# A change to a kernel

A Trainium2 kernel in Tile. Each change is traced through the code before it is run; then its result is given, and at the end why.

## The inputs

From the reference program:

~~~python
D_MODEL = 1024
BATCH = 1
SEQ = 256
DEPTH = 2
HEAD_DIM = 64
H_SB = 4
H_FOX = 4
H_MLA = 4
H_DIL = 4
N_HEADS_OUT = H_SB + H_FOX + H_MLA + H_DIL
D_MIX = N_HEADS_OUT * HEAD_DIM
Q_BLOCK = 128
ROPE_THETA = 10000.0
MLA_Q_LORA = 256
MLA_KV_LORA = 128
MLA_NOPE = 64
MLA_ROPE = 32
MLA_V = HEAD_DIM
DIL_BRANCHES = ((128, 1), (512, 4), (2048, 16))
N_BR = len(DIL_BRANCHES)
N_SB = 3 * H_SB * HEAD_DIM
N_FOX = 3 * H_FOX * HEAD_DIM + H_FOX
N_MLA = MLA_Q_LORA + MLA_KV_LORA + MLA_ROPE
N_DIL = 3 * N_BR * H_DIL * HEAD_DIM
N_IN = N_SB + N_FOX + N_MLA + N_DIL
N_GROUPS = 4
EXPERTS_PER_GROUP = 4
N_EXPERTS = N_GROUPS * EXPERTS_PER_GROUP
TOP_K = 2
D_EXPERT = 512
MOE_BLOCK = 256
LN_EPS = 1e-5
RMS_EPS = 1e-6
D_FF = ((8 * D_MODEL // 3 + 127) // 128) * 128
FFN_HALF = 0.5
N_SUB = 3
ML_HEADS = 4
ML_QK = D_MODEL // 2
ML_V = D_MODEL
ML_DK = ML_QK // ML_HEADS
ML_DV = ML_V // ML_HEADS
ML_CHUNK = 64
ML_IN = 2 * ML_QK + 2 * ML_V + 2 * ML_HEADS
MB_EXPAND = 2
MB_GROUPS = 4
def setup_inputs(seed=0):
    out = dict(first_inputs(seed))
    for name, value in second_inputs(seed + 1).items():
        if name != "x":
            out[name + "_2"] = value
    return out
def setup_inputs(seed=0):
    import zlib
    import numpy as np
    out = dict(_drawn_inputs(seed))
    spreads = {}
    factors = {'b_forget': 3.361,
     'g_cq': 7.152,
     'g_ckv': 5.346,
     'g_head': 4.293,
     'b_group': 8.0,
     'b_expert': 8.0,
     'mb_conv_b_2': 8.0,
     'mb_D_2': 3.714}
    for name, (base, spread) in spreads.items():
        noise = np.random.default_rng([zlib.crc32(name.encode()), seed]).standard_normal(out[name].shape)
        drawn = base * np.exp(spread * noise) if base else spread * noise
        out[name] = __import__('jax').numpy.asarray(drawn.astype(out[name].dtype))
    for name, factor in factors.items():
        out[name] = (out[name] * factor).astype(out[name].dtype)
    return out
~~~

## The kernel

This version passes the check below. Parts that the changes do not touch are left out, as marked.

~~~python
import math
from collections import deque
from contextlib import ExitStack
import numpy as np
import ml_dtypes
import concourse.bass as bass
import concourse.tile as tile
from concourse import mybir
F32 = mybir.dt.float32
F32R = mybir.dt.float32r
BF16 = mybir.dt.bfloat16
I32 = mybir.dt.int32
AF = mybir.ActivationFunctionType
OP = mybir.AluOpType
AX = mybir.AxisListType
PSUM = bass.MemoryType.PSUM
P = 128
NEG = -1e30
D = 1024
KT = 8
DFF = 2816
# ... lines 22 to 27 stand in the diff
LN_EPS = 1e-5
EPS = 1e-6
def _consts():
    i = np.arange(P)
    f, fo = [], {}
    def addf(name, a):
        a = np.asarray(a, np.float32).reshape(P, -1)
        fo[name] = (sum(x.shape[1] for x in f), a.shape[1])
        f.append(a)
# ... lines 37 to 39 left out
    addf("triu1", np.concatenate([triu, np.ones((P, P))], 1))
    addf("ntriu1", -np.concatenate([triu, np.ones((P, P))], 1))
    addf("iota4m", np.broadcast_to(np.arange(4) - 4.0, (P, 4)))
    addf("iota16m", np.broadcast_to(np.arange(16) - 16.0, (P, 16)))
    addf("iota", np.broadcast_to(np.arange(128.0), (P, 128)))
    pos = np.arange(256, dtype=np.float32)
    for name, half in (("dil", 32), ("mla", 16)):
        inv = np.float32(10000.0) ** (-np.arange(half, dtype=np.float32) / np.float32(half))
        ang = pos[:, None] * inv.astype(np.float32)[None, :]
        c, s = np.cos(ang), np.sin(ang)
        cc = np.concatenate([c, c], 1).reshape(2, P, 2 * half).transpose(1, 0, 2)
        ss = np.concatenate([-s, s], 1).reshape(2, P, 2 * half).transpose(1, 0, 2)
# ... lines 52 to 57 left out
    def addb(name, a):
        a = np.asarray(a, np.float32).reshape(P, -1)
        bo[name] = (sum(x.shape[1] for x in b), a.shape[1])
        b.append(a)
# ... lines 62 to 69 left out
    addb("striu", (i[:, None] < i[None, :]))
    addb("ones", np.ones((P, P)))
# ... lines 72 to 74 left out
class Bank:
    def __init__(self, k, t):
        self.k, self.t, self.started = k, t, False
    def mm(self, out, lhsT, rhs, stop=False):
        self.k.nc.tensor.matmul(out, lhsT, rhs, start=not self.started, stop=stop)
        self.started = True
    def add(self, out, lhsT, rhs):
        self.k.nc.tensor.matmul(out, lhsT, rhs, start=False, stop=True, skip_group_check=True)
    def mm3(self, out, l, r, stop=False):
        self.mm(out, l[0], r[0])
        self.mm(out, l[1], r[0])
        self.mm(out, l[0], r[1], stop)
class K:
    def __init__(self, ctx, tc, A):
        self.tc, self.nc, self.A = tc, tc.nc, A
# ... lines 90 to 92 left out
        self.cp = pool("cp", bufs=1)
        self.sm = pool("sm", bufs=8)
        self.up = pool("up", bufs=1)
        self.free = {UNIT: deque("u%d" % i for i in range(N_UNIT)), HALF: deque("h%d" % i for i in range(N_HALF))}
        self.held = {}
# ... lines 98 to 103 left out
        self.X = [None, None]
# ... lines 105 to 110 left out
        self.F = lambda n: cf[:, _FO[n][0]:_FO[n][0] + _FO[n][1]]
        self.B = lambda n: cb[:, _BO[n][0]:_BO[n][0] + _BO[n][1]]
        self.ones, self.negones = self.F("triu1")[:, P:], self.F("ntriu1")[:, P:]
# ... lines 114 to 118 left out
    def take(self, shape, name, dt=F32):
        n = math.prod(shape)
        size = HALF if n <= HALF else UNIT
        tag = self.free[size].popleft()
        v = self.up.tile([P, size], dt, name=name, tag=tag)[:, :n]
        if len(shape) == 2:
            v = v.rearrange("p (a b) -> p a b", a=shape[0])
        elif len(shape) == 3:
            v = v.rearrange("p (a b c) -> p a b c", a=shape[0], b=shape[1])
        self.held[id(v)] = (v, size, tag)
        return v
    def give(self, *vs):
        for v in vs:
            if isinstance(v, (list, tuple)):
                self.give(*v)
            elif id(v) in self.held:
                _, size, tag = self.held.pop(id(v))
                self.free[size].append(tag)
    def mm(self, out, lhsT, rhs, start=True, stop=True):
        self.nc.tensor.matmul(out, lhsT, rhs, start=start, stop=stop)
    def tr(self, out, in_):
        n = in_.shape[0]
        self.nc.tensor.transpose(out, in_, self.ident[:n, :n])
    def bank(self, pool, tag, name="ps"):
        return pool.tile([P, 512], F32, name=name, tag=tag)
    def ps_mm(self):
        return self.bank(self.pmm, "mm")
    def ps_tr(self):
        return self.bank(self.ptr, "tr")
    def ps_acc(self):
        return self.bank(self.pacc, "acc")
# ... lines 150 to 153 left out
    def small(self, n, dt=F32, tag=None, bufs=8):
        return self.sm.tile([P, n], dt, name="sm%d" % n, tag=tag or "sm%d" % n, bufs=bufs)
    def copy(self, out, in_, eng=None):
        if eng is None:
            self.evq ^= 1
            eng = "v" if self.evq else "s"
        (self.nc.vector.tensor_copy if eng == "v" else self.nc.scalar.copy)(out, in_)
    def rstd(self, ss, scale, eps, n=1):
# ... lines 162 to 176 left out
    def load_w(self, src, kt, n):
        h0 = min(kt, 1024 // n)
        while kt % h0:
            h0 -= 1
        src = src.rearrange("(k p) n -> p k n", p=P)
        def piece(k0):
            w = self.take([h0, n], "w")
            self.nc.sync.dma_start(w, src[:, k0:k0 + h0])
            return w
        return [(k0, h0, lambda k0=k0: piece(k0)) for k0 in range(0, kt, h0)]
    def split(self, k0, h, load, scale=None):
# ... lines 188 to 209 left out
    def xk(self, xT, k, t=None):
        s = slice(0, 256) if t is None else slice(t * P, (t + 1) * P)
        return [x[k // 4][:, k % 4, s] for x in xT]
    def rows_t(self, sp, xT, out, t, first=True, last=True):
        kt = sp[-1][0] + sp[-1][1]
        for k0, h, hi, lo in sp:
            for k in range(h):
                self.mm3(out, self.xk(xT, k0 + k, t), (hi[:, k], lo[:, k]), first and k0 + k == 0, last and k0 + k == kt - 1)
    def dense_rows(self, w, xT, outs):
        kt = w[-1][0] + w[-1][1]
        for k0, h, hi, lo in self.pieces(w):
# ... lines 221 to 223 left out
    def acc_t(self, sp, xT, acc, t, first=True, last=True):
        kb, ke = sp[0][0], sp[-1][0] + sp[-1][1]
        for k0, h, hi, lo in sp:
            for k in range(h):
                for n in range(2):
                    ns = slice(n * 512, (n + 1) * 512)
                    self.mm3(acc[t][n], self.xk(xT, k0 + k, t), (hi[:, k, ns], lo[:, k, ns]), first and k0 + k == kb, last and k0 + k == ke - 1)
    def dense_cols(self, w, blocks, xT):
        kt = w[-1][0] + w[-1][1]
        last = {id(b): i for i, (b, *_) in enumerate(blocks)}
        for k0, h, hi, lo in self.pieces(w):
# ... lines 235 to 237 left out
    def new_xT(self, kt=KT):
        return [[self.take([4, 256], n, F32R) for _ in range(0, kt, 4)] for n in ("xTh", "xTl")]
    def make_xT(self, rows, t, xT, kt=KT, r=None, k0=0, mod=None, bank=None):
        nc = self.nc
        d = self.ident if r is None else self.diag(r)
        for g in range(0, kt, 4):
# ... lines 244 to 253 left out
            if mod is not None:
                src = self.take([4, P], "xTm")
                for j in range(m):
# ... lines 257 to 259 left out
                    else:
                        nc.scalar.activation(src[:, j], ps[:, j], AF.Identity, bias=b, scale=a)
                ps = src[:, :m]
            nc.scalar.copy(h, ps)
            nc.vector.tensor_sub(l, ps, h.bitcast(F32))
            if mod is not None:
                self.give(src)
    def load_params(self):
        nc, A, cp = self.nc, self.A, self.cp
# ... lines 269 to 288 left out
        cols = cp.tile([P, 128 + 96 + 144], F32, name="cols")
        ps = self.ps_tr()
        self.tr(ps[:, :128], r1)
        self.tr(ps[:, 128:224], r2[:96])
        nc.vector.tensor_scalar(cols[:, :48], ps[:, :48], D ** 0.5, None, OP.mult)
        nc.vector.tensor_copy(cols[:, 48:224], ps[:, 48:224])
        ps = self.ps_tr()
        for l in range(2):
            r = self.take([P], "r3")
            nc.sync.dma_start(r[:72], A["ada_b_2"][l].rearrange("(k p) -> k p", p=P))
            self.tr(ps[:, l * 72:(l + 1) * 72], r[:72])
            self.give(r)
        nc.vector.tensor_copy(cols[:, 224:368], ps[:, :144])
        self.cv["ada_b"] = (224, 144)
# ... lines 303 to 309 stand in the diff
            ("b_forget", 8, A["b_forget"].rearrange("l h -> (l h)")),
            ("b_gate", 8, A["ml_b_gate_2"].rearrange("l h -> (l h)")),
# ... lines 312 to 333 stand in the diff
    def rowv(self, name, i=0, n=None):
        o, m = self.rv[name]
        return self.rows[:, o + i:o + i + (n or m - i)]
    def bcast(self, ap):
        b = self.take([D], "bc")
        self.nc.sync.dma_start(b, ap.unsqueeze(0).to_broadcast([P, D]))
        return b
    def log1p_exp(self, pairs):
# ... lines 342 to 344 left out
        with self.tc.issue_after(i.ins):
            for o, _ in pairs:
                i = act(o, o, AF.Exp, scale=-1.0)
        with self.tc.issue_after(i.ins):
            for o, _ in pairs:
                act(o, o, AF.Ln, bias=1.0)
    def mixing(self, l, xT, done):
        nc, A = self.nc, self.A
        V = nc.vector
        win = A["w_in"][l]
        ts = [slice(0, P), slice(P, 256)]
        take, give = self.take, self.give
# ... lines 357 to 369 left out
        def evac_z(dst, ps, scale):
            for s in range(2):
                nc.scalar.mul(dst[64 * s:64 * s + 64, s::2, :], ps[64 * s:64 * s + 64], scale)
# ... lines 373 to 375 left out
        def rope(dst, src, t, hn, half, tab):
            n = 2 * half
            c = self.F("cos_" + tab)[:, t * n:(t + 1) * n]
# ... lines 379 to 386 left out
        def softmax_pv(ss, vs, t, hs, hb, po, pov):
# ... lines 388 to 395 left out
            for i, s in enumerate(ss):
# ... lines 397 to 400 left out
                pt = self.ps_tr()
# ... lines 402 to 411 left out
        def attend(scores, vs, h0, n=1):
# ... lines 413 to 445 left out
        def mla_low():
# ... lines 447 to 457 left out
        def mla_norm():
            if self.cols is None:
                self.load_params()
            for t in range(2):
# ... lines 462 to 470 left out
                pt = self.ps_tr().rearrange("p (j q) -> p j q", j=4)
# ... lines 472 to 476 left out
        def sb_qk():
# ... lines 478 to 494 left out
        def sb_v_fox_q():
# ... lines 496 to 499 left out
        def fox_kv():
# ... lines 501 to 503 left out
        def sb_attention():
            sqT, skT, lf = self.sqT, self.skT, self.lf
            k0, k1 = [Bank(self, self.ps_acc()) for _ in range(2)], Bank(self, self.ps_acc())
# ... lines 507 to 534 left out
            ws = []
# ... lines 536 to 549 left out
        def mla_up():
            self.qmT, self.kmT, self.vm = z4("qmT"), z4("kmT"), vrows()
            for t in range(2):
# ... lines 553 to 566 left out
                for src, dst, sc in ((q, self.qmT, 96.0 ** -0.5), (k, self.kmT, None)):
                    pt = self.ps_tr().rearrange("p (j q) -> p j q", j=4)
# ... lines 569 to 584 left out
        def fox_attention():
            def scores(bks, ss, t, hs, hb):
                nk = P * (t + 1)
                bk, s = bks[0], ss[0]
# ... lines 589 to 600 left out
        def dil_qk(c):
# ... lines 602 to 608 left out
            for t in range(2):
                r = t2("dr")
                rope(r.rearrange("p (h d) -> p h d", h=8), ps[t].rearrange("p (h d) -> p h d", h=8), t, 8, 32, "dil")
                pt = self.ps_tr().rearrange("p (j q) -> p j q", j=4)
# ... lines 613 to 621 left out
        def dil_v(c):
            if c == 0:
                self.dv = [vrows() for _ in range(3)]
            n = 256 if c else 512
            w = self.load_w(win[:, 3492 + 512 * c:3492 + 512 * c + n], KT, n)
            ps = [self.ps_mm()[:, :n] for _ in range(2)]
            self.dense_rows(w, xT, ps)
            for t in range(2):
                for i in range(n // 256):
                    nc.scalar.copy(self.dv[2 * c + i][:, t, :, :64], heads(ps[t][:, i * 256:(i + 1) * 256]))
        def dil_attention():
            def scores(bks, ss, t, hs, hb):
                nk = P * (t + 1)
                for i in range(3):
                    for j in range(hb):
                        bks[i].mm(ss[i][:, j], self.dq[i][:, hs + j, ts[t]], self.dk[i][:, (hs + j) // 2, :nk])
                    msk = self.B("dil")[:, i * 256 + 256 - nk:i * 256 + 256]
                    bks[i].mm(ss[i], self.identb, msk[:, None, :].to_broadcast([P, hb, nk]), True)
            yield from attend(scores, self.dv, 12, 3)
            give(self.dq, self.dk, self.dv)
            yield
        def project(h0):
            sp = self.splits(self.load_w(A["w_out"][l][64 * h0:64 * h0 + 256], 2, D), self.col("g_head", 8 * l + h0 // 2, 2))
            for t in range(2):
                for n in range(2):
                    p = self.ps_mm()
                    for k, _, hi, lo in sp:
                        ns = slice(n * 512, (n + 1) * 512)
                        self.mm3(p, self.xk(oT, h0 // 2 + k, t), (hi[:, 0, ns], lo[:, 0, ns]), k == 0, k == 1)
                    x = self.X[t][:, n * 512:(n + 1) * 512]
                    if t in added:
                        V.tensor_add(x, x, p)
                    else:
                        V.scalar_tensor_tensor(x, x, ALPHA, p, OP.mult, OP.add)
# ... lines 656 to 659 left out
                    done(t)
                if t == 0:
                    yield
            if added[1] == 4:
                give(oT)
            yield
# ... lines 666 to 672 stand in the diff
            elif c in dense:
                dense[c]()
            elif c in "012":
                dil_qk(int(c))
            elif c in "34":
                dil_v(int(c) - 3)
            else:
                give(xT)
    def mixed(self, w, xT, rv, bv, outs_v, c0, bc, outs_c):
        kt = w[-1][0] + w[-1][1]
        for k0, h, hi, lo in self.pieces(w):
            for k in range(h):
                kk = k0 + k
                for b in range(2):
                    c = c0 + b * P
# ... lines 688 to 697 stand in the diff
        for n in range(2):
            nc.vector.bn_stats(st[:, 6 * n:6 * n + 6], s[:, n * 512:(n + 1) * 512])
# ... lines 700 to 836 stand in the diff
            return h
        def down(p, h):
            pt = self.ps_tr()
            for j in range(4):
                self.tr(pt[:, j * P:(j + 1) * P], h[:, j * P:(j + 1) * P])
# ... lines 842 to 851 stand in the diff
                give(w)
            give(hT)
            for n in range(2):
# ... lines 855 to 904 stand in the diff
                    V.tensor_mul(tm2, oh, pos[:, t])
                    V.tensor_reduce(pe, tm2, AX.X, OP.add)
# ... lines 907 to 925 stand in the diff
                    for k0, hh, load in w:
                        wt = load()
                        for k in range(hh):
                            self.mm(ps, xo[:, k0 + k], wt[:, k], k0 + k == 0, k0 + k == KT - 1)
                        self.give(wt)
                    hp.append(ps)
                self.give(xo)
                h = self.take([512], "ho")
                nc.scalar.activation(h, hp[0], AF.Silu)
                V.tensor_mul(h, h, hp[1])
                pt = self.ps_tr()
                for j in range(4):
                    self.tr(pt[:, j * P:(j + 1) * P], h[:, j * P:(j + 1) * P])
                self.give(h)
# ... lines 940 to 962 stand in the diff
                key, it = self.ada_its[0]
                self.tc.cur_priority += LATE
                next(it)
                self.tc.cur_priority -= LATE
                if key in self.mods:
# ... lines 968 to 970 left out
    def ada_steps(self, key):
        nc, A = self.nc, self.A
        i, s = divmod(key, 3)
        ca = self.cact
        cols = self.cp.tile([P, 24], F32, name="modc", tag="modc%d" % key)
        def sums(c, acc):
            ps = self.ps_tr()
            for j in range(4):
                self.mm(ps[:, j:j + 1], acc[:, j * P:(j + 1) * P], self.ones[:, 0:1])
            self.give(acc)
# ... lines 981 to 985 left out
            elif c >= 4:
                nc.vector.tensor_scalar(o, o, (1.0 if s == 1 else 0.5) * D ** 0.5, None, OP.mult)
        prev = None
        for c in range(7):
            if prev is not None:
                sums(c - 1, prev)
            if c < 6:
                c0 = s * 3 * D + c * 512
                src = A["ada_w_2"][i][:, c0:c0 + 512].rearrange("(k p) n -> p k n", p=P)
                prev = self.take([512], "adac")
                for k0 in range(0, KT, 2):
                    wt = self.take([2, 512], "adaw")
                    nc.sync.dma_start(wt, src[:, k0:k0 + 2])
                    for k in range(2):
                        cc = ca[:, k0 + k:k0 + k + 1]
                        if k0 + k == 0:
                            nc.vector.tensor_scalar(prev, wt[:, k], cc, None, OP.mult)
                        else:
                            nc.vector.scalar_tensor_tensor(prev, wt[:, k], cc, prev, OP.mult, OP.add)
                    self.give(wt)
# ... lines 1006 to 1022 left out
        ss = self.small(2, tag="ss2")
# ... lines 1024 to 1030 left out
        self.make_xT(self.X[t], t, xT, r=r, mod=(mod[:, :8], mod[:, 8:16]), bank=self.ps_tr if t else self.ps_mm)
# ... lines 1032 to 1045 left out
    def ffn(self, xT, i, j, done):
        nc, A = self.nc, self.A
        w1, w3, w2 = A["ffn_w1_2"][i, j], A["ffn_w3_2"][i, j], A["ffn_w2_2"][i, j]
        acc = self.new_acc()
# ... lines 1050 to 1077 left out
        def up(c):
            n = chunks[c][1]
            ps = [self.ps_mm()[:, :n] for _ in range(2)]
            self.dense_rows(W1(c), xT, ps)
            g = [silu(p, n) for p in ps]
            ps = [self.ps_mm()[:, :n] for _ in range(2)]
            self.dense_rows(W3(c), xT, ps)
            gT = new_gT()
            for t in range(2):
                gate(g[t], ps[t], n, t, gT)
            return gT
        def down(c, gT):
            for sp in self.pieces(W2(c)):
                for t in range(2):
                    self.acc_t([sp], gT, acc, t, c == 0 and sp[0] == 0, False)
            self.give(gT)
# ... lines 1094 to 1113 left out
    def mlstm(self, xT, done):
        nc, A = self.nc, self.A
        V = nc.vector
        win = A["ml_w_in_2"][0]
        ts = [slice(0, P), slice(P, 256)]
        take, give = self.take, self.give
        T = lambda shape, name: self.sm.tile([P] + shape, F32, name=name, tag=name, bufs=1)
# ... lines 1121 to 1131 left out
        ps = [self.ps_mm()[:, :8] for _ in range(2)]
# ... lines 1133 to 1162 left out
        nc.scalar.activation(EM, EM, AF.Exp, scale=-1.0)
# ... lines 1164 to 1183 left out
        for h in range(4):
            bk = Bank(self, self.ps_acc())
# ... lines 1186 to 1213 left out
        hT = self.new_xT()
        sp = [self.splits(self.load_w(win[:, 2048 + c * 512:2560 + c * 512], KT, 512)) for c in range(2)]
        for t in range(2):
            for c in range(2):
                p = self.ps_mm()
                self.rows_t(sp[c], xT, p, t)
                og = take([512], "og")
# ... lines 1221 to 1227 left out
        acc = self.new_acc()
# ... lines 1229 to 1234 left out
    def mamba(self, xT, done):
        nc, A = self.nc, self.A
        V = nc.vector
        win = A["mb_w_in_2"][0]
        ts = [slice(0, P), slice(P, 256)]
        take, give = self.take, self.give
        T = lambda shape, name, bufs=1: self.sm.tile([P] + shape, F32, name=name, tag=name, bufs=bufs)
# ... lines 1242 to 1253 left out
        ps = [self.ps_mm()[:, :32] for _ in range(2)]
# ... lines 1255 to 1290 left out
        BT, CT = take([4, 256], "BT"), take([4, 256], "CT")
# ... lines 1292 to 1296 left out
        pt = self.ps_tr().rearrange("p (g n) -> p g n", g=4)
# ... lines 1298 to 1300 left out
        for t in range(2):
            pt = self.ps_tr().rearrange("p (g n) -> p g n", g=4)
# ... lines 1303 to 1306 left out
        def x_rows(g):
# ... lines 1308 to 1310 left out
            for t in range(2):
                pt = self.ps_tr()
# ... lines 1313 to 1374 left out
        for g in range(4):
            nxt = x_rows(g + 1) if g < 3 else None
            ys = scan(g, xr)
            if g:
                zs.append(z_rows(g))
            gate(g, ys, zs[g])
            xr = nxt
        give(CT, Br, CB, xT)
        acc = self.new_acc()
        w = self.load_w(A["mb_w_out_2"][0], 2 * KT, D)
        for sp in self.pieces(w[:KT], self.col("mb_norm")):
            for t in range(2):
                self.acc_t([sp], yT, acc, t, sp[0] == 0, False)
        sp = self.splits(w[KT:], self.col("mb_norm"))
        for t in range(2):
            self.acc_t(sp, yT, acc, t, False, True)
            if t:
                give(sp, yT)
            done(t, acc)
    def store_x(self, out):
        for t in range(2):
            self.nc.sync.dma_start(out[0, t * P:(t + 1) * P], self.X[t])
def emit(tc, A, out, upto=99, start=0):
    with ExitStack() as ctx:
# ... lines 1399 to 1402 left out
        def next_xT(n, t):
# ... lines 1404 to 1407 left out
            if n < 4:
                k.make_xT(k.X[t], t, box["xT"])
# ... lines 1410 to 1412 left out
        for m in host:
            if m < start:
                k.modulate([i for i in host[m] if i + 4 >= start])
                k.tick(99)
        for n in range(start, min(10, upto)):
            k.modulate(host.get(n, []))
            if n == start:
# ... lines 1420 to 1429 stand in the diff
            elif n < 4:
                k.moe(n // 2, lambda t, n=n: next_xT(n + 1, t))
            else:
                i, s = divmod(n - 4, 3)
                def sub_done(t, acc, n=n):
                    k.sub_post(acc, t)
                    next_xT(n + 1, t)
                    if n == 9:
                        nc = tc.nc
                        nc.sync.dma_start(out[0, t * P:(t + 1) * P], k.X[t])
# ... lines 1440 to 1445 left out
            k.tick(99)
        if min(10, upto) < 10:
            k.store_x(out)
_INS = ['x', 'w_in', 'b_forget', 'g_cq', 'g_ckv', 'w_uq', 'w_ukv', 'g_head', 'w_out', 'ln1_g', 'ln1_b', 'w_group',
        'b_group', 'w_expert', 'b_expert', 'w1', 'w3', 'w2', 'ln2_g', 'ln2_b', 'c_2', 'ada_w_2', 'ada_b_2',
# ... lines 1451 to 1453 left out
def kernel(**inputs):
# ... lines 1455 to 1457 left out
    arrays, A = {}, {}
    host = {n: np.ascontiguousarray(inputs[n]) for n in _INS}
    host["const_f"], host["const_b"] = _CF, _CB
    for name, a in host.items():
        arrays["in_%s_dram" % name] = a
        A[name] = nc.dram_tensor("in_%s_dram" % name, a.shape, mybir.dt.from_np(a.dtype), kind="ExternalInput").ap()
# ... lines 1464 to 1468 left out
~~~

## The check

Each version is built for the chip and then run in the instruction-level simulator with its race detector on. The run must end, and the outputs must be finite and agree with the reference within bounds. A version can fail by a data race, a semaphore race, a deadlock, NaN or inf, wrong values, a read of memory that it has not written, or a refusal by the build. The simulator fills memory that was never written with NaN and refuses most reads of bytes that still belong to an earlier tile. Tile gives a tile its slot at its first write; tiles of one tag take their slots in the order in which the code first writes them, while other ready work may be reordered; a deadlock over slots is found when the kernel is built. The race detector takes semaphore waits and drains, with what follows from them, as order. Queue order serves between TensorE's matmuls and transposes, except in the row-tile case below; on another engine it does not order a compute instruction's write after an earlier compute instruction's read, whatever the distance. It also counts as data races, when nothing orders them, two engines on one PSUM bank and 32-partition quadrant, reads included; two matmuls from different row tiles of one tiling mode into one bank and quadrant; and two Pool instructions in which different Q7 cores both read or both write the same 16 partitions, the cores being counted from each operand's start partition. A wait on an engine's compute instruction covers its earlier compute instructions. Most reads of SBUF or PSUM bytes last written under another tensor's name are refused, padding included.

## Change 1, to the kernel above

~~~diff
--- before.py
+++ after.py
@@ -22,6 +22,8 @@
 ALPHA = (2.0 * 2) ** 0.25
 UNIT, HALF = 1028, 520
 LATE = 100
+KEEP = 14
+OVER_AT = 7
 XORDER = [6, 7, 0, 1, 2, 3, 4, 5]
 MIXORDER = "0l1n234DqDtvDdtukdtSStsFsxtFtFMfMfmMm"
 N_UNIT, N_HALF = 36, 16
@@ -303,7 +305,7 @@
         self.cols = cols
         self.cact = cp.tile([P, 8], F32, name="cact")
         nc.scalar.activation(self.cact, self.col("c"), AF.Silu)
-        row = self.take([112], "row")
+        row = self.take([152], "row")
         o = 0
         self.rv = {}
         for name, n, ap in (
@@ -312,22 +314,24 @@
             ("dt_bias", 32, A["mb_dt_bias_2"].rearrange("l h -> (l h)")),
             ("A_log", 32, A["mb_A_log_2"].rearrange("l h -> (l h)")),
             ("mb_D", 32, A["mb_D_2"].rearrange("l h -> (l h)")),
+            ("route0", 4, A["b_group"][0]),
+            ("", 16, A["b_expert"][0]),
+            ("route1", 4, A["b_group"][1]),
+            ("", 16, A["b_expert"][1]),
         ):
             nc.sync.dma_start(row[0:1, o:o + n], ap.unsqueeze(0))
             self.rv[name] = (o, n)
             o += n
-        rows = cp.tile([P, 112], F32, name="rowsb")
+        rows = cp.tile([P, 152], F32, name="rowsb")
         nc.gpsimd.partition_broadcast(rows, row[0:1])
         self.rows = rows
         self.give(r1, r2, row)
         self.router = []
         for l in range(2):
             wr = cp.tile([P, KT, 20], F32, name="wr%d" % l)
-            br = cp.tile([20, 1], F32, name="br%d" % l)
             for a, b, n in ((0, 4, "group"), (4, 20, "expert")):
                 nc.sync.dma_start(wr[:, :, a:b], A["w_" + n][l].rearrange("(k p) n -> p k n", p=P))
-                nc.sync.dma_start(br[a:b], A["b_" + n][l].unsqueeze(1))
-            self.router.append((wr, br))
+            self.router.append(wr)
     def col(self, name, i=0, n=None):
         o, m = self.cv[name]
         return self.cols[:, o + i:o + i + (n or m - i)]
@@ -666,7 +670,8 @@
         added = {}
         steps = {"S": sb_attention(), "M": mla_attention(), "F": fox_attention(), "D": dil_attention(),
                  "s": project(0), "f": project(4), "m": project(8), "d": project(12)}
-        dense = {"l": mla_low, "q": sb_qk, "v": sb_v_fox_q, "k": fox_kv, "n": mla_norm, "u": mla_up, "t": self.tick}
+        dense = {"l": mla_low, "q": sb_qk, "v": sb_v_fox_q, "k": fox_kv, "n": mla_norm, "u": mla_up, "t": self.tick,
+                 "w": lambda: self.prefetch(KEEP)}
         for c in MIXORDER:
             if c in steps:
                 next(steps[c])
@@ -688,10 +693,6 @@
                     bc.mm3(outs_c[b], (hi[:, k, c:c + P], lo[:, k, c:c + P]), self.xk(xT, kk), kk == kt - 1 and b == 1)
                 for t in range(2):
                     bv.mm3(outs_v[t], self.xk(xT, kk, t), (hi[:, k, rv[0]:rv[1]], lo[:, k, rv[0]:rv[1]]), kk == kt - 1 and t == 1)
-    def residual(self, acc, t, out):
-        for n in range(2):
-            ns = slice(n * 512, (n + 1) * 512)
-            self.nc.vector.scalar_tensor_tensor(out[:, ns], self.X[t][:, ns], ALPHA, acc[t][n], OP.mult, OP.add)
     def layernorm(self, s, g, b):
         nc = self.nc
         st = self.small(12, tag="bns")
@@ -700,137 +701,133 @@
         mv = self.small(2, tag="bna")
         nc.vector.bn_aggr(mv, st)
         r = self.rstd(mv[:, 1:2], 1.0, LN_EPS)
-        nc.vector.scalar_tensor_tensor(s, s, mv[:, 0:1], g, OP.subtract, OP.mult)
-        nc.vector.scalar_tensor_tensor(s, s, r, b, OP.mult, OP.add)
+        for n in range(2):
+            ns = slice(n * 512, (n + 1) * 512)
+            nc.vector.scalar_tensor_tensor(s[:, ns], s[:, ns], mv[:, 0:1], g[:, ns], OP.subtract, OP.mult)
+        for n in range(2):
+            ns = slice(n * 512, (n + 1) * 512)
+            nc.vector.scalar_tensor_tensor(s[:, ns], s[:, ns], r, b[:, ns], OP.mult, OP.add)
+    def experts(self, l):
+        A = self.A
+        for p in range(8):
+            for name, kt, n in (("w1", KT, 512), ("w3", KT, 512), ("w2", 4, D)):
+                for pair in zip(*(self.load_w(A[name][l, 2 * p + c], kt, n) for c in range(2))):
+                    for _, _, load in pair:
+                        yield load()
+    def prefetch(self, keep):
+        while len(self.free[UNIT]) > keep:
+            self.ahead.append(next(self.stream))
+    def weight(self):
+        return self.ahead.popleft() if self.ahead else next(self.stream)
+    def route(self, l, t):
+        nc = self.nc
+        V = nc.vector
+        take, give = self.take, self.give
+        if t == 0:
+            T = lambda shape, name, dt=F32: self.sm.tile([P] + shape, dt, name=name, tag=name, bufs=1)
+            self.G, self.pos, self.Ab, self.Ds = T([2, 16], "G"), T([2, 16], "pos"), T([2, 16], "Ab", BF16), []
+        G, pos, Ab = self.G, self.pos, self.Ab
+        xT = [take([4, P], "xTf") for g in range(2)]
+        for g in range(2):
+            ps = self.ps_tr().rearrange("p (j q) -> p j q", j=4)
+            for j in range(4):
+                self.tr(ps[:, j], self.X[t][:, (4 * g + j) * P:(4 * g + j + 1) * P])
+            self.copy(xT[g], ps, "vs"[g])
+        pl = self.ps_tr()[:, :20]
+        for k in range(KT):
+            self.mm(pl, xT[k // 4][:, k % 4], self.router[l][:, k], k == 0, k == KT - 1)
+        give(xT)
+        sm = lambda n, name: self.small(n, tag="rt" + name, bufs=2)
+        L = sm(20, "L")
+        V.tensor_tensor(L, pl, self.rowv("route%d" % l, 0, 20), OP.add)
+        four = lambda a: a.rearrange("p (g e) -> p g e", e=4)
+        wide = lambda a: a[:, :, None].to_broadcast([P, a.shape[1], 4])
+        i4 = self.F("iota4m")[:, None, :]
+        def first_max(v, n, name):
+            m, oh, i = sm(n, name + "m"), sm(4 * n, name + "h"), sm(n, name + "i")
+            V.tensor_reduce(m, four(v), AX.X, OP.max)
+            V.tensor_tensor(four(oh), four(v), wide(m), OP.is_equal)
+            V.tensor_tensor(four(oh), four(oh), i4.to_broadcast([P, n, 4]), OP.mult)
+            V.tensor_reduce(i, four(oh), AX.X, OP.min)
+            V.tensor_tensor(four(oh), wide(i), i4.to_broadcast([P, n, 4]), OP.is_equal)
+            return m, oh
+        m1, oh1 = first_max(L, 5, "a")
+        og, oe1 = wide(oh1[:, 0:4]), oh1[:, 4:20]
+        e = sm(16, "e")
+        V.scalar_tensor_tensor(e, oe1, -3e38, L[:, 4:20], OP.mult, OP.add)
+        m2, oe2 = first_max(e, 4, "b")
+        As = sm(16, "As")
+        V.tensor_add(As, oe1, oe2)
+        V.tensor_tensor(four(As), four(As), og, OP.mult)
+        V.tensor_copy(Ab[:, t], As)
+        pr = self.ps_tr()[:, :16]
+        self.mm(pr, self.B("striu"), Ab[:, t], True, t == 0)
+        if t:
+            self.mm(pr, self.B("ones"), Ab[:, 0], False, True)
+        V.scalar_tensor_tensor(pos[:, t], pr, 1.0, As, OP.add, OP.mult)
+        V.tensor_scalar(pos[:, t], pos[:, t], -1.0, None, OP.add)
+        Ds = [take([8, 64], "Ds") for q in range(2)]
+        i64 = self.F("iota")[:, :64][:, None, :].to_broadcast([P, 8, 64])
+        for q in range(2):
+            V.tensor_tensor(Ds[q], i64, pos[:, t, 8 * q:8 * q + 8][:, :, None].to_broadcast([P, 8, 64]), OP.is_equal)
+        self.Ds.append(Ds)
+        ex, gd, sg, den, g1, g2, e2 = sm(4, "ex"), sm(4, "gd"), sm(1, "sg"), sm(4, "dn"), sm(4, "g1"), sm(4, "g2"), sm(16, "e2")
+        V.tensor_sub(ex, m2, m1[:, 1:5])
+        V.tensor_scalar(gd, L[:, 0:4], m1[:, 0:1], None, OP.subtract)
+        nc.scalar.activation(ex, ex, AF.Exp)
+        nc.scalar.activation(gd, gd, AF.Exp)
+        V.tensor_reduce(sg, gd, AX.X, OP.add)
+        V.tensor_scalar(den, ex, 1.0, sg, OP.add, OP.mult)
+        V.reciprocal(g1, den)
+        V.tensor_mul(g2, ex, g1)
+        V.tensor_tensor(four(e2), four(oe2), wide(g2), OP.mult)
+        V.tensor_tensor(four(oe1), four(oe1), wide(g1), OP.mult)
+        V.tensor_add(e2, e2, oe1)
+        V.tensor_tensor(G[:, t].rearrange("p (g e) -> p g e", e=4), four(e2), og, OP.mult)
     def moe(self, l, done):
         nc, A, tc = self.nc, self.A, self.tc
         V = nc.vector
-        ts = [slice(0, P), slice(P, 256)]
         take, give = self.take, self.give
         T = lambda shape, name, dt=F32: self.sm.tile([P] + shape, dt, name=name, tag=name, bufs=1)
-        G, pos, cnt, Ab = T([2, 16], "G"), T([2, 16], "pos"), T([16], "cnt"), T([2, 16], "Ab", BF16)
-        nj = self.sm.tile([1, 1], I32, name="nj", tag="nj", bufs=1)
-        wr, br = self.router[l]
-        xh, xl, Ds = [], [], []
-        i4 = self.F("iota4m")
-        i64 = self.F("iota")[:, :64][:, None, :].to_broadcast([P, 16, 64])
-        for t in range(2):
-            xT = take([KT, P], "xTf")
-            for g in range(2):
-                ps = self.ps_tr().rearrange("p (j q) -> p j q", j=4)
-                for j in range(4):
-                    self.tr(ps[:, j], self.X[t][:, (4 * g + j) * P:(4 * g + j + 1) * P])
-                self.copy(xT[:, 4 * g:4 * g + 4], ps)
-            pl = self.ps_mm()[:20, :P]
-            for k in range(KT):
-                self.mm(pl, wr[:, k], xT[:, k], k == 0, k == KT - 1)
-            lT_ = take([P], "lT")
-            lT = lT_[:20]
-            nc.scalar.activation(lT, pl, AF.Identity, bias=br)
-            pt = self.ps_tr()[:, :20]
-            self.tr(pt, lT)
-            give(xT, lT_)
-            L = self.small(20, tag="L", bufs=2)
-            V.tensor_copy(L, pt)
-            sm = lambda n, name: self.small(n, tag="rt" + name, bufs=2)
-            def first_max(v, name):
-                m, oh, i = sm(1, name + "m"), sm(4, name + "h"), sm(1, name + "i")
-                V.tensor_reduce(m, v, AX.X, OP.max)
-                V.scalar_tensor_tensor(oh, v, m, i4, OP.is_equal, OP.mult)
-                V.tensor_reduce(i, oh, AX.X, OP.min)
-                V.tensor_scalar(oh, i4, i, None, OP.is_equal)
-                return m, oh
-            gl, el = L[:, 0:4], L[:, 4:20].rearrange("p (g e) -> p g e", g=4)
-            gm, ohg = first_max(gl, "g")
-            sel = sm(16, "sel").rearrange("p (g e) -> p g e", g=4)
-            og = ohg[:, :, None].to_broadcast([P, 4, 4])
-            V.tensor_tensor(sel, el, og, OP.mult)
-            e4 = sm(4, "e4")
-            V.tensor_reduce(e4, sel.rearrange("p g e -> p e g"), AX.X, OP.add)
-            m1, oh1 = first_max(e4, "a")
-            V.scalar_tensor_tensor(e4, oh1, -3e38, e4, OP.mult, OP.add)
-            m2, oh2 = first_max(e4, "b")
-            a4 = sm(4, "a4")
-            V.tensor_add(a4, oh1, oh2)
-            As = sm(16, "As")
-            V.tensor_tensor(As.rearrange("p (g e) -> p g e", g=4), og, a4[:, None, :].to_broadcast([P, 4, 4]), OP.mult)
-            V.tensor_copy(Ab[:, t], As)
-            pr = self.ps_tr()[:, :16]
-            self.mm(pr, self.B("striu"), Ab[:, t], True, t == 0)
-            if t:
-                self.mm(pr, self.B("ones"), Ab[:, 0], False, True)
-            V.scalar_tensor_tensor(pos[:, t], pr, 1.0, As, OP.add, OP.mult)
-            V.tensor_scalar(pos[:, t], pos[:, t], -1.0, None, OP.add)
-            Ds.append(take([16, 64], "Ds", F32R))
-            V.tensor_tensor(Ds[t], i64, pos[:, t][:, :, None].to_broadcast([P, 16, 64]), OP.is_equal)
-            xh.append(take([D], "xh", F32R))
-            xl.append(take([D], "xl", F32R))
-            nc.scalar.copy(xh[t], self.X[t])
-            V.tensor_sub(xl[t], self.X[t], xh[t].bitcast(F32))
-            ex, gd, sg, den, g1, g2, e2 = sm(1, "ex"), sm(4, "gd"), sm(1, "sg"), sm(1, "dn"), sm(1, "g1"), sm(1, "g2"), sm(4, "e2")
-            V.tensor_sub(ex, m2, m1)
-            nc.scalar.activation(ex, ex, AF.Exp)
-            V.tensor_scalar(gd, gl, gm, None, OP.subtract)
-            nc.scalar.activation(gd, gd, AF.Exp)
-            V.tensor_reduce(sg, gd, AX.X, OP.add)
-            V.scalar_tensor_tensor(den, ex, 1.0, sg, OP.add, OP.mult)
-            V.reciprocal(g1, den)
-            V.tensor_mul(g2, ex, g1)
-            V.tensor_scalar(e2, oh2, g2, None, OP.mult)
-            V.scalar_tensor_tensor(e2, oh1, g1, e2, OP.mult, OP.add)
-            V.tensor_tensor(G[:, t].rearrange("p (g e) -> p g e", g=4), og, e2[:, None, :].to_broadcast([P, 4, 4]), OP.mult)
-        xe = []
-        for q in range(2):
-            ab = [[take([4, 256], "xe") for _ in range(2)] for _ in range(2)]
-            for k in range(KT):
-                ps = self.ps_mm()
-                n = 0
-                for t in range(2):
-                    for x in (xh, xl):
-                        self.mm(ps, x[t][:, k * P:(k + 1) * P], Ds[t][:, 8 * q:8 * q + 8].rearrange("p e s -> p (e s)"), n == 0, n == 3)
-                        n += 1
-                for h in range(2):
-                    self.copy(ab[h][k // 4][:, k % 4], ps[:, h * 256:(h + 1) * 256])
-            xe += ab
-        give(xh, xl)
-        CT = [take([8, P], "CT") for _ in range(2)]
-        for t in range(2):
-            for q in range(2):
+        G, pos, Ab, Ds = self.G, self.pos, self.Ab, self.Ds
+        CT = [[None, None], [None, None]]
+        def dispatch(q):
+            xe = [take([4, 256], "xe") for _ in range(2)]
+            for k in range(0, KT, 2):
+                bk = Bank(self, self.ps_mm())
+                for j in range(2):
+                    for t in range(2):
+                        bk.mm(bk.t[:, j * 256:(j + 1) * 256], self.X[t][:, (k + j) * P:(k + j + 1) * P],
+                              Ds[t][q // 2][:, q % 2 * 4:q % 2 * 4 + 4].rearrange("p e s -> p (e s)"), j == 1 and t == 1)
+                self.copy(xe[k // 4][:, k % 4:k % 4 + 2], bk.t.rearrange("p (j s) -> p j s", j=2))
+            return xe
+        def collect(q):
+            for t in range(2):
                 dg = take([8, 64], "dg")
-                V.tensor_tensor(dg, Ds[t][:, 8 * q:8 * q + 8].bitcast(F32), G[:, t, 8 * q:8 * q + 8][:, :, None].to_broadcast([P, 8, 64]), OP.mult)
+                V.tensor_tensor(dg, Ds[t][q], G[:, t, 8 * q:8 * q + 8][:, :, None].to_broadcast([P, 8, 64]), OP.mult)
+                give(Ds[t][q])
                 dgf = dg.rearrange("p e s -> p (e s)")
                 ps = self.ps_tr().rearrange("p (j q) -> p j q", j=4)
                 for j in range(4):
                     self.tr(ps[:, j], dgf[:, j * P:(j + 1) * P])
-                self.copy(CT[t][:, 4 * q:4 * q + 4], ps)
+                CT[t][q] = take([4, P], "CT")
+                self.copy(CT[t][q], ps)
                 give(dg)
-        give(Ds)
-        pr = self.ps_tr()[:, :16]
-        self.mm(pr, self.B("ones"), Ab[:, 0], True, False)
-        self.mm(pr, self.B("ones"), Ab[:, 1], False, True)
-        V.tensor_copy(cnt, pr)
-        f1, f2, n1 = self.small(16, tag="f16", bufs=2), self.small(16, tag="f16", bufs=2), self.small(1, tag="n1", bufs=2)
-        V.tensor_scalar(f1, cnt, 64.5, None, OP.is_gt)
-        V.scalar_tensor_tensor(f2, cnt, 192.5, f1, OP.is_gt, OP.add)
-        V.tensor_reduce(n1, f2, AX.X, OP.add)
-        V.tensor_copy(nj, n1[0:1])
         acc = [[self.ps_acc() for _ in range(2)] for _ in range(2)]
-        def up(p):
+        def up(p, xe):
             hp = []
-            for name in ("w1", "w3"):
-                ws = [self.load_w(A[name][l, 2 * p + c], KT, 512) for c in range(2)]
+            for _ in range(2):
                 ps = self.ps_mm()
-                for pair in zip(*ws):
-                    w = [load() for _, _, load in pair]
-                    for kk in range(pair[0][1]):
-                        k = pair[0][0] + kk
+                for k0 in range(0, KT, 2):
+                    w = [self.weight() for _ in range(2)]
+                    for k in (k0, k0 + 1):
                         for c in range(2):
                             s0 = (p % 2) * P + 64 * c
-                            self.mm(ps[64 * c:64 * c + 64], xe[p // 2][k // 4][:, k % 4, s0:s0 + 64], w[c][:, kk], k == 0, k == KT - 1)
+                            self.mm(ps[64 * c:64 * c + 64], xe[k // 4][:, k % 4, s0:s0 + 64], w[c][:, k - k0], k == 0, k == KT - 1)
                     give(w)
                 hp.append(ps)
             if p % 2:
-                give(xe[p // 2])
+                give(xe)
             h = take([512], "h")
             nc.scalar.activation(h, hp[0], AF.Silu)
             V.tensor_mul(h, h, hp[1])
@@ -842,10 +839,9 @@
             give(h)
             hT = take([4, P], "hT")
             V.tensor_copy(hT, pt.rearrange("p (j q) -> p j q", j=4))
-            ws = [self.load_w(A["w2"][l, 2 * p + c], 4, D) for c in range(2)]
             py = [self.ps_mm() for _ in range(2)]
-            for k, pair in enumerate(zip(*ws)):
-                w = [load() for _, _, load in pair]
+            for k in range(4):
+                w = [self.weight() for _ in range(2)]
                 for n in range(2):
                     for c in range(2):
                         self.mm(py[n][64 * c:64 * c + 64], hT[:, k, 64 * c:64 * c + 64], w[c][:, 0, n * 512:(n + 1) * 512], k == 0, k == 3)
@@ -855,50 +851,77 @@
                 y = take([512], "y")
                 self.copy(y, py[n])
                 for t in range(2):
-                    self.mm(acc[t][n], CT[t][:, p], y, p == 0, p == 7)
+                    self.mm(acc[t][n], CT[t][p // 4][:, p % 4], y, p == 0, p == 7)
                 give(y)
         for p in range(8):
-            down(p, up(p))
+            if p % 2 == 0:
+                xe = dispatch(p // 2)
+            h = up(p, xe)
+            if p == 0:
+                cnt, nj = T([16], "cnt"), self.sm.tile([1, 1], I32, name="nj", tag="nj", bufs=1)
+                pr = self.ps_tr()[:, :16]
+                self.mm(pr, self.B("ones"), Ab[:, 0], True, False)
+                self.mm(pr, self.B("ones"), Ab[:, 1], False, True)
+                V.tensor_copy(cnt, pr)
+                f1, f2, n1 = self.small(16, tag="f16", bufs=2), self.small(16, tag="f16", bufs=2), self.small(1, tag="n1", bufs=2)
+                V.tensor_scalar(f1, cnt, 64.5, None, OP.is_gt)
+                V.scalar_tensor_tensor(f2, cnt, 192.5, f1, OP.is_gt, OP.add)
+                V.tensor_reduce(n1, f2, AX.X, OP.add)
+                V.tensor_copy(nj, n1[0:1])
+                first = self.first_over(cnt)
+            if p % 4 == 0:
+                collect(p // 4)
+            down(p, h)
+            if p == OVER_AT:
+                ss = [take([D], "x") for t in range(2)]
+                for t in range(2):
+                    nc.scalar.mul(ss[t], self.X[t], ALPHA)
+                v = nc.values_load(nj, min_val=0, max_val=9)
+                e = nc.values_load(first[0], engines=[mybir.EngineType.SP], min_val=0, max_val=15)
+                with tc.If(v > 0):
+                    self.overflow(l, v, G, pos, cnt, first, e, ss)
         give(CT)
-        ss = [take([D], "x") for t in range(2)]
-        for t in range(2):
-            self.residual(acc, t, ss[t])
-        v = nc.values_load(nj, min_val=0, max_val=9)
-        with tc.If(v > 0):
-            self.overflow(l, v, G, pos, cnt, ss)
         gb = [self.bcast(A[n][l]) for n in ("ln2_g", "ln2_b")]
         for t in range(2):
+            for n in range(2):
+                s = ss[t][:, n * 512:(n + 1) * 512]
+                V.tensor_add(s, s, acc[t][n])
             self.layernorm(ss[t], *gb)
             give(self.X[t])
             self.X[t] = ss[t]
             if t:
                 give(gb)
             done(t)
-    def overflow(self, l, njobs, G, pos, cnt, ss):
+    def first_over(self, cnt, base=None):
+        V = self.nc.vector
+        oh, i1 = self.small(16, tag="ovoh", bufs=1), self.small(1, tag="ovi", bufs=1)
+        ei = self.sm.tile([1, 1], I32, name="ei", tag="ei", bufs=1)
+        i16 = self.F("iota16m")
+        if base is None:
+            V.scalar_tensor_tensor(oh, cnt, 64.5, i16, OP.is_gt, OP.mult)
+        else:
+            V.tensor_tensor(oh, cnt, base, OP.is_gt)
+            V.tensor_mul(oh, oh, i16)
+        V.tensor_reduce(i1, oh, AX.X, OP.min)
+        V.tensor_scalar(oh, i16, i1, None, OP.is_equal)
+        V.tensor_scalar(ei, i1[0:1], 16.0, 15.0, OP.add, OP.min)
+        return ei, oh
+    def overflow(self, l, njobs, G, pos, cnt, first, e, ss):
         nc, A, tc = self.nc, self.A, self.tc
         V = nc.vector
         ts = [slice(0, P), slice(P, 256)]
         with tc.tile_pool(name="ov%d" % l, bufs=1) as op:
-            t_ = lambda n, name, dt=F32: op.tile([P, n], dt, name=name)
+            t_ = lambda n, name, dt=F32: op.tile([P, n], dt, name=name, tag=name)
             base = t_(16, "base")
             V.memset(base, 64.0)
-            def job():
-                oh, i1 = t_(16, "oh"), t_(1, "i1")
-                i16 = self.F("iota16m")
-                V.tensor_tensor(oh, cnt, base, OP.is_gt)
-                V.tensor_mul(oh, oh, i16)
-                V.tensor_reduce(i1, oh, AX.X, OP.min)
-                V.tensor_scalar(oh, i16, i1, None, OP.is_equal)
-                ei = op.tile([1, 1], I32, name="ei")
-                V.tensor_scalar(ei, i1[0:1], 16.0, None, OP.add)
-                e = nc.values_load(ei, engines=[mybir.EngineType.SP], min_val=0, max_val=15)
+            def job(e, oh):
                 w1 = self.load_w(A["w1"][l, bass.ds(e, 1)].rearrange("a k n -> (a k) n"), KT, 512)
                 w3 = self.load_w(A["w3"][l, bass.ds(e, 1)].rearrange("a k n -> (a k) n"), KT, 512)
                 b1, tm = t_(1, "b1"), t_(16, "tm")
                 V.tensor_mul(tm, oh, base)
                 V.tensor_reduce(b1, tm, AX.X, OP.add)
                 V.scalar_tensor_tensor(base, oh, 128.0, base, OP.mult, OP.add)
-                cT = op.tile([P, 256], F32, name="cT")
+                cT = self.take([256], "cT")
                 Ds = []
                 for t in range(2):
                     pe, ge, tm2 = t_(1, "pe%d" % t), t_(1, "ge%d" % t), t_(16, "tm2%d" % t)
@@ -907,19 +930,23 @@
                     V.tensor_sub(pe, pe, b1)
                     V.tensor_mul(tm2, oh, G[:, t])
                     V.tensor_reduce(ge, tm2, AX.X, OP.add)
-                    Dt, dg = t_(P, "Dt%d" % t), t_(P, "dg%d" % t)
+                    Dt, dg = self.take([P], "Dt"), self.take([P], "dg")
                     V.tensor_scalar(Dt, self.F("iota"), pe, None, OP.is_equal)
                     V.tensor_scalar(dg, Dt, ge, None, OP.mult)
                     Ds.append(Dt)
                     pt = self.ps_tr()[:, :P]
                     self.tr(pt, dg)
                     V.tensor_copy(cT[:, ts[t]], pt)
+                    self.give(dg)
                 xo = self.take([KT, P], "xo")
-                for k in range(KT):
-                    ps = self.ps_tr()[:, :P]
-                    for t in range(2):
-                        self.mm(ps, self.X[t][:, k * P:(k + 1) * P], Ds[t], t == 0, t == 1)
-                    self.copy(xo[:, k], ps)
+                for g in range(2):
+                    bk = Bank(self, self.ps_tr())
+                    for j in range(4):
+                        k = 4 * g + j
+                        for t in range(2):
+                            bk.mm(bk.t[:, j * P:(j + 1) * P], self.X[t][:, k * P:(k + 1) * P], Ds[t], j == 3 and t == 1)
+                    self.copy(xo[:, 4 * g:4 * g + 4], bk.t.rearrange("p (j q) -> p j q", j=4))
+                self.give(Ds)
                 hp = []
                 for w in (w1, w3):
                     ps = self.ps_mm()
@@ -940,23 +967,26 @@
                 hT = self.take([4, P], "hTo")
                 V.tensor_copy(hT, pt.rearrange("p (j q) -> p j q", j=4))
                 w2 = self.load_w(A["w2"][l, bass.ds(e, 1)].rearrange("a k n -> (a k) n"), 4, D)
-                y = self.take([D], "yo")
-                w2 = [load() for _, _, load in w2]
+                y = [self.take([512], "yo") for _ in range(2)]
+                ps = [self.ps_mm() for _ in range(2)]
+                for k in range(4):
+                    wt = w2[k][2]()
+                    for n in range(2):
+                        self.mm(ps[n], hT[:, k], wt[:, 0, n * 512:(n + 1) * 512], k == 0, k == 3)
+                    self.give(wt)
                 for n in range(2):
-                    ns = slice(n * 512, (n + 1) * 512)
-                    ps = self.ps_mm()
-                    for k in range(4):
-                        self.mm(ps, hT[:, k], w2[k][:, 0, ns], k == 0, k == 3)
-                    self.copy(y[:, ns], ps)
+                    self.copy(y[n], ps[n])
                     for t in range(2):
-                        pa = self.ps_acc()
-                        self.mm(pa, cT[:, ts[t]], y[:, ns])
-                        V.tensor_add(ss[t][:, ns], ss[t][:, ns], pa)
-                self.give(y, hT, w2)
-            job()
+                        p = self.ps_mm()
+                        self.mm(p, cT[:, ts[t]], y[n])
+                        s = ss[t][:, n * 512:(n + 1) * 512]
+                        V.tensor_add(s, s, p)
+                self.give(y, hT, cT)
+            job(e, first[1])
             with tc.If(njobs > 1):
                 with tc.For_i(1, njobs, 1):
-                    job()
+                    ei, oh = self.first_over(cnt, base)
+                    job(nc.values_load(ei, engines=[mybir.EngineType.SP], min_val=0, max_val=15), oh)
     def tick(self, n=1):
         for _ in range(n):
             if self.ada_its:
@@ -1420,10 +1450,12 @@
                 for t in range(2):
                     next_xT(n, t)
             if n in (0, 2):
+                k.stream, k.ahead = k.experts(n // 2), deque()
                 def mix_done(t, n=n):
                     if t == 0:
                         box["gb"] = [k.bcast(A[v][n // 2]) for v in ("ln1_g", "ln1_b")]
                     k.layernorm(k.X[t], *box["gb"])
+                    k.route(n // 2, t)
                     if t:
                         k.give(box["gb"])
                 k.mixing(n // 2, box["xT"], mix_done)
~~~

### Trace

1. Hunks in order.
- Constants `KEEP`, `OVER_AT`.
- `row`/`rowsb` grow to 152 columns with four router-bias entries; `br` is removed.
- `dense` gains "w".
- `residual` is removed.
- `layernorm` works in halves.
- New `experts`, `prefetch`, `weight`, `route`: tags "rt*", HALF tiles `xTf` and `Ds`, banks "tr".
- `moe`: `dispatch` per four experts, `collect` per eight, streamed weights, the overflow block after p=7 with `acc` still live, `ss` from `nc.scalar.mul`.
- `first_over`; the `overflow` job with borrowed tiles and "mm" banks.
- `emit`: sets the stream, calls `route` in `mix_done`.

2. Bias row. Offsets are b_forget 0, b_gate 8, dt_bias 16, A_log 48, mb_D 80, route0 112, "" 116, route1 132, "" 136, ending at 152. `rowv("route1", 0, 20)` reads 132:152. Each column of `row[0:1]` is written by a DMA before the broadcast. `load_params` runs from "n" in MIXORDER, before `done`. Closed.

3. Is "w" ever run? MIXORDER is unchanged and contains no "w", so `prefetch` never runs. `ahead` stays empty and `weight()` always advances the generator.

4. Stream order. `load_w(…, 8, 512)` has h0=2, so four pieces; the generator yields (k0=0,c=0), (0,1), (2,0), … `up` takes two weights per k0 in 0,2,4,6 and reads `w[c][:, k-k0]`. w2 has h0=1, four pieces, and `down` takes two per k. Per p that is 8+8+8=24 on both sides, 192 in all. The pieces match.

5. Route arithmetic. `pl` is [128,20] with tokens on partitions: lhsT `xT[k//4][:, k%4]` is [128,128], rhs is [128,20]. `first_max(L,5)` views 5 groups of 4. Values iota-4 are negative at the maximum and 0 elsewhere, so the min gives the first maximum. `oh1[:,0:4]` is the group one-hot; `m1[:,1:5]` holds the expert maxima. `e` masks the first expert and the second maximum follows. g1 = 1/((1+ex)·sg), g2 = ex·g1, and G is masked by `og`. `oe1` is overwritten only after `As` read it, with dependences tracked by Tile. ex is exp of a value at most 0, so nothing overflows. Each VectorE op reads at most one PSUM tensor. This equals the old result.

6. `dispatch` flags. `Bank` starts only the first matmul; columns 256:512 then find clear bits and overwrite, t=1 accumulates. The Trainium skill (PSUM) allows `first_mm` only on the first matmul of the bank with disjoint columns. In overflow, four 128-column parts of a "tr" bank do the same. Columns [q%2*4 : +4] of `Ds[t][q//2]` select experts 4q..4q+3; `up` reads s0=(p%2)*128+64c. Indices agree for p=0, 3 and 7.

7. Is `Ds` given away too early? `collect(0)` runs at p=0 and gives `Ds[t][0]`; `dispatch(1)` at p=2 still reads it. `collect(1)` at p=4 gives `Ds[t][1]`, read by `dispatch(3)` at p=6. If the tag were retaken in between, the new tile's first write would wait for a later read; where that read sits behind it in the "mm" order, that is a deadlock. So the FIFO must be counted.

8. HALF queue, 16 tags, nothing else held. At p=0 four Ds are out: 12 free. `h` leaves 11, `dg` leaves 10, then Ds[0][0] is appended behind those 10. Later takes: CT 1, dg 2, CT 3, hT 4, y 5, y 6; for p=1: h 7, hT 8, y 9, y 10. The tenth empties the tags ahead of it; Ds[0][0] is now the head, not taken. p=2 starts with `dispatch(1)`, whose takes are xe [4,256]=1024, a UNIT. Only `up(2)`'s `h` takes Ds[0][0]'s tag, after the read. Ds[1][0] lies further back.

9. At p=4, Ds[0][1], Ds[1][1] and two CT are out: again 12 free, 10 after h and dg, 10 takes before `dispatch(3)`. Same zero margin, and it holds. Retaking after the read is ordered by Tile's release, which covers every accessor.

10. Does anything hold a further HALF tag during `moe`? `adac` is [512] and survives between steps of an ada generator. But `k.tick(99)` runs after each n, so generators finish before `moe`, which itself has no tick in its printed lines. `row` is given. X, gb and oT are UNITs. Mixing's give lines are partly left out; the printed ones release their tiles. A tile kept for ever there would break step 8, but none is printed.

11. Overflow. `acc` stays in four "acc" banks across the If; the job no longer calls `ps_acc`, so those banks are untouched. `p = self.ps_mm()` with ps[1] still live: ps[0] is freed by `copy(y[0])`, the first p takes that slot, the second waits at most for the VectorE add, which depends on nothing later. No cycle.

12. `first_over` without overflow: oh is 0, i1=0, 0+16=16, min with 15 gives 15, within the bound of `values_load`, which now runs outside the If. With overflow the first job uses cnt>64.5, the same integers as cnt>64. In the loop, base has been raised by 128 before the next search. Takes and gives in the job balance: cT, Dt, dg, xo, h, hT, y, weights.

13. `ss`: `scalar.mul` writes all of each tile, overflow adds, then `V.tensor_add(s, s, acc)` adds the rest; ALPHA·X+acc+overflow equals the old sum. X is read by p=6's dispatch and the job before `give(self.X[t])`. `CT[t][p//4][:, p%4]` is written by `collect` at p=0 and 4, before `down`.

14. `layernorm` halves cover 0:1024 with the same scalars. Removing `residual` leaves no printed caller. Space: the row grows 160 bytes, the overflow pool loses cT, Dt and dg; growth is small.

15. No step ends in a failure. The riskiest access is the read of `Ds` after its tag is given; the ten-tag queue of steps 8 and 9 closes it with no spare tag. The remaining doubt is an unseen held HALF tile, which could give a slot deadlock. The forecast is a pass.

Verdict before the run: it passes the check (chance of passing: 77 in 100).

### Result

The version deadlocked.

~~~text
DeadlockException: Deadlock detected!
Tile sm16_3550 (needed by I-3537, BassTileConditionalBlock from kernel.py::986) is waiting for a slot of tag 'ovoh' of pool 'sm' (bufs=1); all of that tag's slots are held by sm16_2372.
If the tiles on a line above must be live at the same time, raise bufs= for their tag or give some of them another tag.
  line 1497, in kernel: with tile.TileContext(nc, schedule_with_timeline_sim=True) as tc:
~~~

## Trying a fix

The message says that the conditional block I-3537 needs sm16_3550, of tag 'ovoh' (bufs=1), while sm16_2372 holds the only slot. `first_over` makes `oh` under that tag. `moe` now calls it at p == 0, outside the If, and passes the tile on; its last readers stand in `job(e, first[1])`, inside `tc.If(v > 0)`. In the same block, the loop calls `self.first_over(cnt, base)`, which takes a second 'ovoh'. A block is scheduled as one unit, so its start waits for a release that only its own contents can bring. Moving the first search out of the block while sharing a one-slot tag set this off. Both masks need slots. 'ovi' and 'ei' share the helper, but their outer tiles are last read before the If, by `tensor_scalar` and `values_load`. A second 'ovoh' slot suffices.

~~~diff
--- before.py
+++ after.py
@@ -895,5 +895,5 @@
     def first_over(self, cnt, base=None):
         V = self.nc.vector
-        oh, i1 = self.small(16, tag="ovoh", bufs=1), self.small(1, tag="ovi", bufs=1)
+        oh, i1 = self.small(16, tag="ovoh", bufs=2), self.small(1, tag="ovi", bufs=1)
         ei = self.sm.tile([1, 1], I32, name="ei", tag="ei", bufs=1)
         i16 = self.F("iota16m")
~~~

The outer mask keeps one slot through the block and the loop's mask gets the other. The loop body is traced once, so two slots cover each layer, and the next layer's first mask follows the block's release. The cost is 64 bytes per partition before padding, while the overflow pool has lost `cT`, `Dt` and `dg`. The main risk is a fault that the deadlock hid, in the HALF tags or in the new routing; the traced counts argue against one. Chance of passing: 82 in 100.

The patched version passed the check.

The run confirms that a second 'ovoh' slot removes the deadlock; the patched version was not run on a chip. This cures the fault, gives up 64 bytes per partition and no part of the change, and shows no further place to mend. One reading needs correcting: "a release that only its own contents can bring". The named block, at line 986, is `with tc.If(njobs > 1):`, and `job(e, first[1])` stands before it, in the outer block.

## Why change 1 failed

A tile made outside a conditional block and read inside it keeps its slot past every request within. By the message, that reaches through nesting: the inner `tc.If(njobs > 1)` needs a slot for the loop's mask, while the mask from `moe` is likely released only when the enclosing `tc.If(v > 0)` ends, and that block contains the waiter. The language's rule that an If is scheduled as a discrete unit is where this comes from; the nested form rests on the message and is not spelled out in the code.

Before the change, `job` made `oh` itself from the overflow pool, and no `oh` came in from outside. The mask of the first job was made and last read inside the outer block, before the inner block, so it did not have to keep a slot while the loop's mask was made. Both were made as `oh` in that pool with bufs=1, so the two shared its one slot.

On a chip. The build stops while the instructions are being ordered, so no program exists and nothing reaches a chip.

The trace in hindsight. Step 15 is false where it says that no step ends in a failure and forecasts a pass. The gap that let it through is in step 12. That step worked through the arithmetic of `first_over`, the clamp to 15 and the takes and gives of the job, but never quoted `self.small(16, tag="ovoh", bufs=1)`. The trace weighed slots for the `take`/`give` tiles and the "mm" banks, but not for the one-slot tags of the `sm` pool. Two printed facts would have shown the danger: `first[1]` crosses into `tc.If(v > 0)`, and the loop nested there calls `first_over` again with the same tags.

Step 11 let the second `p` wait in the "mm" banks as though the pool had exactly two slots. The bufs of that pool are not printed, but the kernel that passed already holds two such banks at once in `hp`, so two is the tightest case and the step stands.

Steps 8 and 9 recount correctly: 12 free tags, 10 left ahead of the returned one, 10 takes before the next dispatch. The patched version keeps that early give of `Ds` and passes. No such count was made for the tags of `first_over`, and step 15 then named an unseen HALF tile as the only remaining doubt.

To carry over. When a change moves the first call of a tile-making helper outside a conditional block and leaves a second call nested in it, list each tag of the helper, count its tiles that are made outside and still read inside that block, and check that its bufs leaves a slot for the tiles made inside. With bufs=1 a single such tile is enough to block.
